# A change to a kernel

A Trainium2 kernel in Tile. Each change is traced through the code before it is run; then its result is given, and at the end why.

## The inputs

From the reference program:

~~~python
D_MODEL = 1024
BATCH = 1
SEQ = 1024
DEPTH = 1
D_MIX = 1024
HG_HEADS = 4
HG_KDIM = 128
HG_VDIM = 128
HG_WIDTH = HG_HEADS * HG_VDIM
HG_CHUNK = 64
SW_HEADS = 4
SW_HDIM = 64
SW_WIDTH = SW_HEADS * SW_HDIM
SW_PATTERNS = ((128, 1), (512, 4), (2048, 16))
SW_BLOCK = 128
RK_HEADS = 4
RK_HDIM = 64
RK_WIDTH = RK_HEADS * RK_HDIM
RK_DECAY_LORA = 64
RK_AAA_LORA = 64
RK_MV_LORA = 32
RK_GATE_LORA = 128
RK_GN_EPS = 64e-5
HG_IN = 4 * HG_WIDTH
SW_IN = 3 * SW_WIDTH
RK_IN = 3 * RK_WIDTH + RK_DECAY_LORA + RK_AAA_LORA + RK_GATE_LORA
N_IN = HG_IN + SW_IN + RK_IN
D_FF = 2816
CONV_W = 3
PLE_DIM = 256
NORM_EPS = 1e-6
kernel_name = 'hymba_style_hgrn2_dilated_rwkv7_hybrid'
~~~

The reference program's inputs, by name, type and shape:

~~~text
x: float32 [1, 1024, 1024]
p: float32 [1, 1, 1024, 256]
w_in: float32 [1, 1024, 3840]
w_out: float32 [1, 1024, 1024]
norm_mix_g: float32 [1, 1024]
norm_ffn_g: float32 [1, 1024]
norm_ple_g: float32 [1, 1024]
final_norm_g: float32 [1024]
hgrn_lower_bounds: float32 [1, 512]
hgrn_gnorm_g: float32 [1, 512]
rwkv_mu: float32 [1, 1024]
rwkv_w0: float32 [1, 256]
rwkv_w2: float32 [1, 64, 256]
rwkv_a0: float32 [1, 256]
rwkv_a2: float32 [1, 64, 256]
rwkv_g2: float32 [1, 128, 256]
rwkv_k_k: float32 [1, 256]
rwkv_k_a: float32 [1, 256]
rwkv_r_k: float32 [1, 4, 64]
rwkv_ln_w: float32 [1, 256]
rwkv_ln_b: float32 [1, 256]
rwkv_v0: float32 [0, 256]
rwkv_v1: float32 [0, 256, 32]
rwkv_v2: float32 [0, 32, 256]
ffn_up: float32 [1, 1024, 5632]
ffn_conv_w: float32 [1, 3, 5632]
ffn_conv_b: float32 [1, 5632]
ffn_down: float32 [1, 2816, 1024]
ple_proj: float32 [1, 256, 1024]
ple_gate: float32 [1, 1024, 1024]
~~~

## The kernel

This version passes the check below. Parts that the changes do not touch are left out, as marked.

~~~python
import math
from contextlib import ExitStack
from itertools import chain
import numpy as np
import concourse.bass as bass
import concourse.tile as tile
from concourse import mybir
F32 = mybir.dt.float32
F32R = mybir.dt.float32r
U8 = mybir.dt.uint8
AF = mybir.ActivationFunctionType
ALU = mybir.AluOpType
AX = mybir.AxisListType
PSUM = bass.MemoryType.PSUM
P = 128
T = 1024
HT = 512
ND = 8
NFF = 22
EPS = 1e-6
GN_EPS = 64e-5
EXP_M05 = math.exp(-0.5)
PC_MIX, PC_FFN, PC_PLE, PC_FIN = 0, 8, 16, 24
PC_LB, PC_GN, PC_MU = 32, 36, 40
PC_W0, PC_A0, PC_KK, PC_KA, PC_RK, PC_LNW, PC_LNB = 48, 50, 52, 54, 56, 58, 60
PC_CW, PC_CB = 62, 62 + 132
PC_LORA = PC_CB + 44
PC_G2 = PC_LORA + 256
NPC = PC_G2 + 256
CC_ID, CC_BONE, CC_MSK, CC_Q, CC_HG, CC_RU = 0, 128, 256, 512, 640, 640 + 9 * 128
NC0 = 640
NCC = CC_RU + 128
# ... lines 33 to 37 left out
    same = (pp // 64) == (ff // 64)
# ... lines 39 to 55 left out
def interleave(order, streams):
    live = dict(streams)
    while live:
        for s in order:
            if s in live and next(live[s], STOP) is STOP:
                del live[s]
def handover(a, b, steps=14):
    for _ in range(steps):
        next(a)
        yield
    for i, _ in enumerate(b):
        if i == 1:
            for _ in a:
                yield
        yield
STOP = object()
class Trunk:
    def __init__(self, tc, a, out, dbg=None, stop=None):
        self.tc, self.nc, self.a, self.out = tc, tc.nc, a, out
        self.dbg = dbg or {}
        self.stop = stop
        self.uid = 0
    def nm(self, s):
        self.uid += 1
        return f"{s}_{self.uid}"
    def load_w(self, src):
        nc = self.nc
        raw = self.wpool.tile([P, 1024], F32, tag="wraw", name=self.nm("wraw"), bufs=2)
        nc.sync.dma_start(raw, src)
        return self.split_w(raw)
    WB = 6
    def split2(self, src, eng):
        nc = self.nc
        hi = self.wpool.tile([P, HT], F32R, tag="whi", name=self.nm("whi"), bufs=self.WB)
        self.cast = nc.scalar.copy(hi, src).ins
        lo = self.wpool.tile([P, HT], F32R, tag="wlo", name=self.nm("wlo"), bufs=self.WB)
        eng.tensor_tensor(lo, src, hi.bitcast(F32), ALU.subtract)
        return hi, lo
    def split_w(self, raw):
        parts = []
        for b in (0, 1):
            self.uid += 1
            parts.append(self.split2(raw[:, b * HT:(b + 1) * HT], self.nc.gpsimd if self.uid % 2 else self.nc.vector))
        def w(k):
            hi, lo = parts[k // 4]
            s = slice((k % 4) * P, (k % 4 + 1) * P)
            return hi[:, s], lo[:, s]
        return w
    def mm3(self, ps, w, x, first, last, halves=(0, 1)):
        nc = self.nc
        (wh, wl), (xh, xl) = w, x
        for hf in halves:
            nc.tensor.matmul(ps[hf], wh, xh[hf], start=first, stop=False)
        for hf in halves:
            nc.tensor.matmul(ps[hf], wh, xl[hf], start=False, stop=False)
        for hf in halves:
            nc.tensor.matmul(ps[hf], wl, xh[hf], start=False, stop=last)
    def dense(self, ps, w, X, ks, halves=(0, 1)):
        ks = list(range(ks)) if isinstance(ks, int) else ks
        for k in ks:
            self.mm3(ps, w(k), X[k], k == ks[0], k == ks[-1], halves)
    def xall(self):
        X = [({}, {}) for _ in range(ND)]
        for h in (1, 0):
            for k in range(ND):
                X[k][0][h] = self.xpool[h].tile([P, HT], F32R, tag=f"xh{k}", name=self.nm("xh"), bufs=1)
                X[k][1][h] = self.xpool[h].tile([P, HT], F32R, tag=f"xl{k}", name=self.nm("xl"), bufs=1)
        return X
    def split_x(self, dst, hf, src, alt=0):
        nc = self.nc
        hi, lo = dst
        nc.scalar.copy(hi[hf], src)
        eng = nc.gpsimd if alt else nc.vector
        eng.tensor_tensor(lo[hf], src, hi[hf].bitcast(F32), ALU.subtract)
    def rstd_bcast(self, acc, scale, eps, mxp):
        nc = self.nc
        ps, pb = mxp if isinstance(mxp, (tuple, list)) else (mxp.tile([P, n], F32, tag="mx", name=self.nm("ps_ss")) for n in (4, HT))
        return self.rstd_spread(self.rstd(ps, (acc,), scale, eps), pb)
    def rstd(self, ps, accs, scale=1.0 / 1024, eps=EPS):
        nc = self.nc
        for i, acc in enumerate(accs):
            n = acc.shape[1] // P
            pi = ps[:, n * i:n * i + n]
            for tb in range(n):
                nc.tensor.matmul(pi[:, tb:tb + 1], acc[:, tb * P:(tb + 1) * P], self.ones, start=True, stop=True)
            r = self.spool.tile([P, n], F32, tag="rst", name=self.nm("rst"), bufs=2)
            if i == 0:
                nc.vector.tensor_scalar(r, pi, scale, eps, ALU.mult, ALU.add)
            else:
                nc.vector.scalar_tensor_tensor(r, pi, scale, rl, ALU.mult, ALU.add)
            rl = r
        r2 = self.spool.tile([P, n], F32, tag="rst2", name=self.nm("rst2"), bufs=2)
        nc.gpsimd.tensor_tensor(r2, r, self.mhalf[:, :n], ALU.pow)
        return r2
    def rstd_spread(self, r2, pb):
        nc = self.nc
        for tb in range(r2.shape[1]):
            nc.tensor.matmul(pb[:, tb * P:(tb + 1) * P], r2[:, tb:tb + 1].broadcast_to([P, P]), self.ident,
                             start=True, stop=True, is_transpose=True)
        return pb
    def spread2(self, pb, r, n):
        for tb in range(n):
            for h in (0, 1):
                self.nc.tensor.matmul(pb[64 * h:64 * h + 64, tb * P:(tb + 1) * P],
                                      r[:, 2 * tb + h:2 * tb + h + 1].broadcast_to([P, 64]), self.ident,
                                      start=True, stop=True)
    def sq_acc(self, acc, src, first):
        nc = self.nc
        if first:
            nc.scalar.activation(acc, src, AF.Square)
        else:
            t = self.spool.tile([P, HT], F32, tag="sqt", name=self.nm("sqt"), bufs=2)
            nc.scalar.activation(t, src, AF.Square)
            nc.vector.tensor_tensor(acc, acc, t, ALU.add)
    def norm_apply(self, pb, h, g0, hf, X, pool=None):
        nc = self.nc
        for k in range(ND):
            t = (pool or self.spool).tile([P, HT], F32, tag="sqt", name=self.nm("nrm"), bufs=4 if pool else 2)
            nc.vector.scalar_tensor_tensor(t, h(k), self.par[:, g0 + k:g0 + k + 1], pb, ALU.mult, ALU.mult)
            self.split_x(X[k], hf, t, alt=k % 2)
    def build(self):
        tc, nc = self.tc, self.nc
        with ExitStack() as st:
            e = st.enter_context
            self.cpool = e(tc.tile_pool(name="const", bufs=1))
            self.spool = e(tc.tile_pool(name="small", bufs=2))
            self.wpool = e(tc.tile_pool(name="w", bufs=2))
            self.zpool = e(tc.tile_pool(name="z", bufs=1, space=bass.MemoryType.DRAM))
# ... lines 184 to 190 left out
            with tc.tile_pool(name="keep", bufs=1) as keep:
# ... lines 192 to 194 left out
            e(self.pool("edge", side="right")).tile([P, 40], F32, name="edge")
# ... lines 196 to 200 left out
            self.pxp = emb.enter_context(self.pool("px", side="right"))
            pb = self.phase_out(hp, mix[0], emb)
            self.ffn_norm(1, pb)
            psm.close()
            for n, ks in (("p6", range(4)), ("p5", range(4, ND))):
                self.TX[n] = [[self.xpool[1].tile([P, HT], F32R, tag=f"x{c}{k}", name=f"t{n}{c}{k}", bufs=1) for c in "hl"]
# ... lines 207 to 215 left out
    def pool(self, name, **kw):
        return self.tc.tile_pool(name=name, reuse_waits="tile", **{"bufs": 1, **kw})
    def slot(self, s):
        return self.slots.tile([P, T], F32, tag="slot", name=self.nm(s), bufs=self.NSLOT)
    def setup(self):
        nc = self.nc
        cp = self.cpool
        self.par = cp.tile([P, NPC], F32, name="par")
        self.cst = cp.tile([P, NC0], F32, name="cst")
# ... lines 225 to 228 left out
        self.cmask = cp.tile([P, NCC - NC0], U8, name="cmask")
        self.umask = self.cmask[:, CC_RU - NC0:CC_RU - NC0 + P]
        few = cp.tile([P, 8], F32, name="few")
# ... lines 232 to 236 left out
        self.mhalf = cp.tile([P, 16], F32, name="mhalf")
        nc.vector.memset(self.mhalf, -0.5)
        self.omm = cp.tile([P, 8], F32, name="omm")
    def load_params(self):
        nc = self.nc
        nc.sync.dma_start(self.cst, self.a["cst"][:, :NC0])
        nc.gpsimd.dma_start(self.par[:, PC_LORA:], self.a["par"][:, PC_LORA:])
        nc.gpsimd.tensor_scalar(self.omm, self.par[:, PC_MU:PC_MU + 8], -1.0, 1.0, ALU.mult, ALU.add)
    def load_masks(self, tp):
        t = tp.tile([P, NCC - NC0], F32, name="ctmp")
        self.nc.gpsimd.dma_start(t, self.a["cst"][:, NC0:])
        self.nc.gpsimd.tensor_copy(self.cmask, t)
    def hgmask(self, l):
        o = CC_HG - NC0 + l * P
        return self.cmask[:, o:o + P]
    def proj(self, j):
        ps = self.early.pop(j, None)
        if ps is None:
            w = self.load_w(self.a["w_in"][j])
            ps = self.dps.tile([P, T], F32, tag="dp", name=self.nm("dp"))
            self.dense({0: ps[:, :HT], 1: ps[:, HT:]}, w, self.X, ND)
        return ps
    def scale(self, ps, r):
        self.nc.vector.tensor_tensor(ps, ps, r, ALU.mult)
    def phase_mix(self):
        nc, tc = self.nc, self.tc
        self.mix_norm()
        with tc.tile_pool(name="slots", bufs=1) as slots:
# ... lines 265 to 269 left out
        with tc.tile_pool(name="hg", bufs=1) as slots, tc.tile_pool(name="sw", bufs=1) as sp:
# ... lines 271 to 273 left out
            self.swmask = sp.tile([P, T], F32, name="swmask")
            nc.scalar.dma_start(self.swmask, self.a["swm"])
            A = handover(self.hgrn_head(0), self.hgrn_head(2))
            B = handover(self.hgrn_head(1), self.hgrn_head(3))
# ... lines 278 to 281 left out
    TURNS = [i * 33 // 22 for i in range(23)]
    def mix_norm(self):
        nc = self.nc
        X = self.xall()
        self.X = X
        self.R = self.keep.tile([P, T], F32, name="rstd")
# ... lines 288 to 291 left out
        with self.tc.tile_pool(name="st", bufs=1) as sp:
            dummy = sp.tile([P, 1], F32, name="dummy")
            nc.scalar.activation(dummy, self.ones, AF.Square)
            nc.sync.dma_start(self.par[:, :PC_LORA], self.a["par"][:, :PC_LORA])
            xs = [[sp.tile([P, 2, HT], F32, name=f"x{k}_{hf}") for k in range(4)] for hf in (0, 1)]
            xT = self.a["xT"].rearrange("(a two) p t -> a p two t", two=2)
            raws = {}
            for hf, sl in enumerate(halves):
                raws[hf] = self.wpool.tile([P, 1024], F32, tag="wraw", name=self.nm("wraw"), bufs=2)
# ... lines 301 to 305 left out
            self.early = {j: self.dps.tile([P, T], F32, tag="dp", name=self.nm("dp")) for j in (0, 1)}
            self.early[2] = ps0.tile([P, T], F32, name="dp2")
            for hf, sl in enumerate(halves):
                acc = sp.tile([P, HT], F32, tag="sacc", name=self.nm("acc"), bufs=2)
                for k in range(ND):
                    x = xs[hf][k // 2][:, k % 2, :]
                    hi, lo = X[k][0][hf], X[k][1][hf]
                    nc.scalar.activation(hi, x, AF.Copy, scale=g[:, k:k + 1])
                    nc.vector.scalar_tensor_tensor(lo, x, g[:, k:k + 1], hi.bitcast(F32), ALU.mult, ALU.subtract)
                    for j in (0, 1):
                        self.mm3({hf: self.early[j][:, sl]}, w[j](k), X[k], k == 0, k == ND - 1, (hf,))
                    t = sp.tile([P, HT], F32, tag="ssq", name=self.nm("ssq"), bufs=4) if k else acc
# ... lines 318 to 320 left out
                pb = self.rstd_bcast(acc, 1.0 / 1024, EPS, [ps0.tile([P, n], F32, tag="n", name=self.nm("ps_ss"), bufs=2)
                                                            for n in (4, HT)])
                nc.scalar.copy(self.R[:, sl], pb)
                if hf == 0:
                    w[2] = self.load_w(self.a["w_in"][2])
                self.dense({hf: self.early[2][:, sl]}, w[2], X, ND, halves=(hf,))
    def project_rest(self, js):
        nc = self.nc
        for j in js:
            ps = self.proj(j)
            t = self.keep.tile([P, T], F32, tag="zst", name=self.nm("zst"), bufs=2)
# ... lines 332 to 337 left out
            d = self.zpool.tile([P, T], F32, tag=f"z{j}", name=f"z{j}")
            nc.sync.dma_start(d, t)
            self.z[j] = d
    def finish(self, kind, dst, src, r):
        if kind == 2:
            self.nc.vector.tensor_tensor(dst, src, r, ALU.mult)
        else:
            self.scale(src, r)
            self.nc.scalar.activation(dst, src, AF.Sigmoid)
        if kind in (1, 3):
            self.nc.vector.tensor_tensor(dst, dst, src, ALU.mult)
    def project_late(self, js):
        nc = self.nc
        for j in js:
            w = self.load_w(self.a["w_in"][j])
            t = self.keep.tile([P, T], F32, tag="zst", name=self.nm("zst"), bufs=2)
            d = self.zpool.tile([P, T], F32, tag=f"z{j}", name=f"z{j}")
            kind = (j - 8) % 4 if j < 24 else 2
            turn = j < 24 and kind < 3
            for hf in (0, 1):
                ps = self.mxp.tile([P, HT], F32, tag="mx", name=self.nm("zp"))
# ... lines 359 to 369 left out
    def zload(self, j, pool_slot, eng=None):
        t = pool_slot("zl")
        (eng or self.nc.sync).dma_start(t, self.z[j])
        return t
    def mix_in(self, j, ti, name, slot=None):
        nc = self.nc
        ps = self.proj(j)
        self.scale(ps, self.R)
        t = (slot or self.slot)(name)
        nc.scalar.activation(t, ps, AF.Copy, scale=self.omm[:, ti:ti + 1])
        nc.vector.scalar_tensor_tensor(t[:, 1:], ps[:, :T - 1], self.par[:, PC_MU + ti:PC_MU + ti + 1],
                                       t[:, 1:], ALU.mult, ALU.add)
        return t
    def rwkv(self):
# ... lines 384 to 390 left out
        for p in (0, 1):
            d = {}
            with tc.tile_pool(name=f"pre{p}", bufs=1) as tp:
# ... lines 394 to 396 left out
            with tc.tile_pool(name=f"rk{p}", bufs=1) as rp:
# ... lines 398 to 405 left out
    FILL = (6, 4, 4, 4)
    def rwkv_prep(self, p, tp, lt, d):
        nc, par = self.nc, self.par
        def tr(name):
            return tp.tile([P, T], F32, tag="tr", name=self.nm(name), bufs=8)
        def col(c):
            return par[:, c + p:c + p + 1]
# ... lines 413 to 419 left out
        nc.scalar.activation(sq, k, AF.Square, scale=col(PC_KK))
        pss = mxp.tile([P, 16], F32, tag="mx", name=self.nm("kks"))
        for tb in range(8):
            nc.tensor.matmul(pss[:, 2 * tb:2 * tb + 2], sq[:, tb * P:(tb + 1) * P], self.bone2, start=True, stop=True)
        r1 = self.spool.tile([P, 16], F32, tag="kr1", name=self.nm("kr1"), bufs=1)
        nc.vector.tensor_scalar(r1, pss, 1e-24, None, ALU.max)
        r2 = self.spool.tile([P, 16], F32, tag="kr2", name=self.nm("kr2"), bufs=1)
        nc.gpsimd.tensor_tensor(r2, r1, self.mhalf, ALU.pow)
        w, a = tr("w"), tr("a")
        for hf in (0, 1):
            sl = slice(hf * HT, (hf + 1) * HT)
            ps = mxp.tile([P, HT], F32, tag="mx", name=self.nm("lo"))
            nc.tensor.matmul(ps, par[0:64, PC_LORA + p * P:PC_LORA + (p + 1) * P], lt[0:64, sl], start=True, stop=True)
            nc.scalar.activation(w[:, sl], ps, AF.Sigmoid, bias=col(PC_W0))
            ps = mxp.tile([P, HT], F32, tag="mx", name=self.nm("lo"))
            nc.tensor.matmul(ps, par[64:128, PC_LORA + p * P:PC_LORA + (p + 1) * P], lt[64:128, sl], start=True, stop=True)
            nc.scalar.activation(a[:, sl], ps, AF.Sigmoid, bias=col(PC_A0))
        nc.scalar.activation(w, w, AF.Exp, scale=-EXP_M05)
# ... lines 438 to 452 left out
        for hf in (0, 1):
            sl = slice(hf * HT, (hf + 1) * HT)
            pb = mxp.tile([P, HT], F32, tag="mx", name=self.nm("kkb"))
            self.spread2(pb, r2[:, 8 * hf:8 * hf + 8], 4)
            nc.vector.scalar_tensor_tensor(kkn[:, sl], k[:, sl], col(PC_KK), pb, ALU.mult, ALU.mult)
        ar = self.slots.tile([P, 16, 2, 64], F32, tag="rk_ar", name=self.nm("ar"), bufs=1)
        def c3(t):
            return t.rearrange("p (c i) -> p c i", i=64)
        g3, kk3 = c3(gam), c3(kkn)
        be, kh = self.slot("bhat"), self.slot("khat")
# ... lines 463 to 473 left out
        gC = self.spool.tile([P, 16], F32, tag="gC", name=self.nm("gC"), bufs=1)
# ... lines 475 to 478 left out
        for hf in (0, 1):
            sl = slice(hf * HT, (hf + 1) * HT)
            pb = mxp.tile([P, HT], F32, tag="mx", name=self.nm("bon"))
# ... lines 482 to 484 left out
    def block_diag(self, pool, name, src, eng):
        if (pool, name) not in self.bd:
            t = pool.tile([P, 4, 2, 64], F32, tag=name, name=self.nm(name), bufs=1)
            self.nc.gpsimd.memset(t, 0.0)
            self.bd[(pool, name)] = t
        t = self.bd[(pool, name)]
        for h in (0, 1):
            q = slice(64 * h, 64 * h + 64)
            (eng.copy if eng is self.nc.scalar else eng.tensor_copy)(t[q, :, h, :], src[q])
        return t
    QUADS = tuple((slice(64 * h, 64 * h + 64), 64 * h) for h in (0, 1))
    def by_head(self, out, *terms):
        for i, (w, o, x) in enumerate(terms):
            for q, c in self.QUADS:
                self.nc.tensor.matmul(out[q], w[q, o + c:o + c + 64], x[q], start=i == 0, stop=i == len(terms) - 1)
    def rwkv_scores(self, p, tp, d):
# ... lines 501 to 504 left out
        for g in range(4):
            cs = slice(4 * g, 4 * g + 4)
            ps = mxp.tile([P, 4, 64], F32, tag="mx", name=self.nm("sc"))
# ... lines 508 to 512 left out
    def rwkv_inverse(self, p, tp, d):
        nc = self.nc
        zs = self.zpool.tile([P, T], F32, tag=f"scz{p}", name=f"scz{p}")
        nc.sync.dma_start(zs, d["sc"].rearrange("p c i -> p (c i)"))
        At = tp.tile([64, 32, 32], F32, tag="tr", name=self.nm("At"), bufs=8)
# ... lines 518 to 522 left out
        Tb = tp.tile([64, 32, 32], F32, tag="tr", name=self.nm("Tb"), bufs=8)
        nc.gpsimd.memset(Tb, 0.0)
        nc.gpsimd.memset(Tb.rearrange("p a b -> p (a b)")[:, 0:1024:33], 1.0)
        tmp = tp.tile([64, 1024], F32, tag="tr", name=self.nm("Tt"), bufs=8)
# ... lines 527 to 532 left out
        Ub = tp.tile([64, 32, 32], F32, tag="tr", name=self.nm("Ub"), bufs=8)
        nc.vector.tensor_copy(Ub, Tb.rearrange("p i c -> p c i"))
        for nm, t, q in (("T", Tb, nc.sync), ("U", Ub, nc.scalar)):
            z = self.zpool.tile([64, T], F32, tag=f"{nm}z{p}", name=f"{nm}z{p}")
            q.dma_start(z, t.rearrange("p i c -> p (i c)"))
            c = self.slots.tile([P, 16, 32], F32, tag=f"rk_{nm}", name=self.nm("Tc"), bufs=1)
# ... lines 539 to 542 left out
    def rwkv_main(self, p, rp, sg, d):
        y = self.slot("y")
        y3 = y.rearrange("p (c v) -> p c v", v=64)
        S = None
        d.update(y=y, y3=y3)
        for g in range(4):
            S = self.rwkv_group(p, g, rp, d, y3, S)
            if g == 2:
                self.rwkv_norm(p, sg, d, 0)()
    def rwkv_norm(self, p, sg, d, hf):
        nc, mxp, par = self.nc, self.mxp, self.par
        y, y3 = d["y"], d["y3"]
        def col(c):
            return par[:, c + p:c + p + 1]
        sl, cs = slice(hf * HT, (hf + 1) * HT), slice(8 * hf, 8 * hf + 8)
        y, y3 = y[:, sl], y3[:, cs, :]
        if hf == 0:
            d["o"] = self.keep.tile([P, T], F32, tag="oc", name=self.nm("oc"), bufs=2)
        o = d["o"][:, sl]
        mean = self.spool.tile([P, 8], F32, tag="kr1", name=self.nm("gnm"), bufs=1)
# ... lines 563 to 566 left out
        var = self.spool.tile([P, 8], F32, tag="kr2", name=self.nm("gnv"), bufs=1)
        nc.vector.tensor_reduce(var, o.rearrange("p (c v) -> p c v", v=64), AX.X, ALU.add)
        nc.vector.tensor_scalar(var, var, 1.0 / 64, GN_EPS, ALU.mult, ALU.add)
        rs = self.spool.tile([P, 8], F32, tag="kr3", name=self.nm("gnr"), bufs=1)
        nc.gpsimd.tensor_tensor(rs, var, self.mhalf[:, :8], ALU.pow)
        nc.vector.tensor_tensor(y3, y3, rs.unsqueeze(2).broadcast_to([P, 8, 64]), ALU.mult)
        def finish():
            pt = mxp.tile([P, HT], F32, tag="mx", name=self.nm("yt"))
            for c in range(4):
                nc.tensor.transpose(pt[:, c * P:(c + 1) * P], y[:, c * P:(c + 1) * P], self.ident)
            nc.vector.tensor_scalar(o, pt, col(PC_LNW), col(PC_LNB), ALU.mult, ALU.add)
            nc.vector.tensor_tensor(o, o, d["bv"][:, sl], ALU.add)
            pg = mxp.tile([P, HT], F32, tag="mx", name=self.nm("pg"))
            nc.tensor.matmul(pg, par[:, PC_G2 + p * P:PC_G2 + (p + 1) * P], sg[:, sl], start=True, stop=True)
            nc.vector.tensor_tensor(o, o, pg, ALU.mult)
            if hf:
                self.o[6 + p] = d["o"]
                self.dump(f"o{6 + p}", d["o"])
        return finish
    def dump(self, name, t):
        if name in self.dbg:
            self.nc.sync.dma_start(self.dbg[name], t)
    def rwkv_group(self, p, g, rp, d, y3, S):
# ... lines 590 to 592 left out
        def c3(t):
            return t.rearrange("p (c i) -> p c i", i=64)[:, cs, :]
        def rt(name, shape, bufs=1):
            return rp.tile(shape, F32, tag=name, name=self.nm(name), bufs=bufs)
# ... lines 597 to 605 left out
        add = self.bd[(rp, "add")]
# ... lines 607 to 611 left out
        RB = rt("rb", [P, 4, 256])
        Kt = rt("kt", [P, 4, P])
        Vt = rt("vt", [P, 4, 64])
        for src, dst in ((abf, Xr[:, :, 0:128]), (bbf, RB[:, :, 128:256]), (kbf, Kt)):
            pt = mxp.tile([P, 4, P], F32, tag="mx", name=self.nm("pt"))
# ... lines 617 to 619 left out
        pt = mxp.tile([P, 2, P], F32, tag="mx", name=self.nm("pt"))
# ... lines 621 to 627 left out
        AB = rt("ABt", [P, 4, P])
        AK = rt("AKt", [P, 4, P])
        RK = rt("RKt", [P, 4, P])
        def spread(dst, src, m, eng):
            eng.tensor_tensor(dst.rearrange("p u (h i) -> p u h i", i=64),
                              src.unsqueeze(2).broadcast_to([P, 4, 2, 64]),
                              msk[:, m, :, :].unsqueeze(1).broadcast_to([P, 4, 2, 64]), ALU.mult)
# ... lines 635 to 641 left out
        Y = rt("Y", [P, 4, P])
        py = mxp.tile([P, 4, P], F32, tag="mx", name=self.nm("py"))
# ... lines 644 to 646 left out
        ps = mxp.tile([P, 4, 64], F32, tag="mx", name=self.nm("sc"))
        for u in range(4):
            for q, _ in self.QUADS:
                nc.tensor.matmul(ps[q, u, :], c3(d["be"])[q, u, :], ar[q, 4 * g + u, 1, :], start=True, stop=True)
        spread(RB[:, :, 0:128], ps, 1, nc.vector)
        ps = mxp.tile([P, 4, 2, 64], F32, tag="mx", name=self.nm("sc"))
# ... lines 653 to 657 left out
        pu = mxp.tile([P, 4, P], F32, tag="mx", name=self.nm("pu"))
# ... lines 659 to 661 left out
        pk = mxp.tile([P, 4, 64], F32, tag="mx", name=self.nm("pk"))
# ... lines 663 to 665 left out
        X = rt("X", [P, 4, 192])
        for hh in (0, 1):
            px = mxp.tile([P, 2, 192], F32, tag="mx", name=self.nm("px"))
# ... lines 669 to 671 left out
        GM = rt("GM", [P, 4, 256])
        addf = add.rearrange("p u a h i -> p u (a h i)")
        for hh in (0, 1):
            pg = mxp.tile([P, 2, 256], F32, tag="mx", name=self.nm("pgm"))
# ... lines 676 to 678 left out
        N = rt("N", [P, 4, 64])
        pn = mxp.tile([P, 4, 64], F32, tag="mx", name=self.nm("pn"))
# ... lines 681 to 683 left out
        py = mxp.tile([P, 4, 64], F32, tag="mx", name=self.nm("pyo"))
        for u in range(4):
# ... lines 686 to 690 left out
            elif c < 15:
                Sn = rt("S", [P, 64], bufs=3)
                pS = mxp.tile([P, 64], F32, tag="mx", name=self.nm("pS"))
# ... lines 694 to 697 left out
            S = Sn
# ... lines 699 to 704 left out
    def hgrn_setup(self):
# ... lines 706 to 708 left out
        e = sp.tile([P, 4], F32, tag="lbe", name="lbe", bufs=1)
        nc.vector.tensor_tensor(e, lb, lb, ALU.subtract)
        nc.scalar.activation(e, e, AF.Exp)
        s = sp.tile([P, 4], F32, tag="lbs", name="lbs", bufs=1)
        nc.vector.reciprocal(s, e)
        nc.vector.tensor_tensor(s, s, e, ALU.mult)
        self.lb = self.cpool.tile([P, 4], F32, name="lb")
        nc.vector.tensor_tensor(self.lb, s, s, ALU.subtract)
        self.olb = self.cpool.tile([P, 4], F32, name="olb")
        nc.vector.tensor_scalar(self.olb, self.lb, -1.0, 1.0, ALU.mult, ALU.add)
    def hgrn_head(self, h):
        nc, mxp, par, spool = self.nc, self.mxp, self.par, self.spool
        j0 = 8 + 4 * h
        def view(t, off, *dims):
            return bass.AP(t.tensor, t.offset + off, [t.ap[0], *dims])
# ... lines 724 to 733 left out
        S = self.slot("hS")
        nc.gpsimd.memset(S[:, HT:], 0.0)
        S3 = [S[:, a:a + HT].rearrange("p (c i) -> p c i", i=P) for a in (0, HT)]
        def mask(l):
            return self.hgmask(l).unsqueeze(1).broadcast_to([P, 4, P])
# ... lines 739 to 741 left out
        for i in (0, 1):
            sc = mxp.tile([P, 4, P], F32, tag="mx", name=self.nm("hsc"))
# ... lines 744 to 747 left out
        def blocks(l):
            n = 1 << (l - 1)
            return n, HT // n, ([HT + n, 2], [2 * n, 256 // n], [1, n])
        def keys(l):
            n, nb, half = blocks(l)
            ks = spool.tile([P, HT], F32, tag="sqt", name=self.nm("ks"), bufs=2)
            nc.scalar.copy(view(ks, 0, [n, 2], [2 * n, nb // 2], [1, n]), view(k, 0, *half))
            return ks
        ks = keys(1)
        yield
        for l in range(1, 8):
            n, nb, half = blocks(l)
            qq = view(qt, 0, *half)
            sc = mxp.tile([P, 4, P], F32, tag="mx", name=self.nm("hsc"))
# ... lines 762 to 780 left out
        V = self.slot("hV")
        for hf in (0, 1):
            pt = mxp.tile([P, HT], F32, tag="mx", name=self.nm("vt"))
# ... lines 784 to 787 left out
        for hf in (0, 1):
            pt = mxp.tile([P, HT], F32, tag="mx", name=self.nm("vt"))
# ... lines 790 to 793 left out
        st = self.slot("hst")
        def at(cc, swap=False):
            c = (4 + cc if cc < 4 else 7 - cc) ^ (4 if swap else 0)
            return slice(c * P, (c + 1) * P)
        for hf in (0, 1):
            pk = mxp.tile([P, 4, P], F32, tag="mx", name=self.nm("hkv"))
# ... lines 800 to 817 left out
        for hf in (0, 1):
            po = mxp.tile([P, 4, P], F32, tag="mx", name=self.nm("hpo"))
# ... lines 820 to 830 left out
        ss = spool.tile([P, 8], F32, tag="hss", name=self.nm("hss"))
        nc.vector.tensor_reduce(ss, sq.rearrange("p (c v) -> p c v", v=P), AX.X, ALU.add)
        nc.vector.tensor_scalar(ss, ss, 1.0 / P, EPS, ALU.mult, ALU.add)
        rs = spool.tile([P, 8], F32, tag="hrs", name=self.nm("hrs"))
# ... lines 835 to 838 left out
        for hf in (0, 1):
            sl = slice((1 - hf) * HT, (2 - hf) * HT)
            pt = mxp.tile([P, HT], F32, tag="mx", name=self.nm("vt"))
# ... lines 842 to 869 left out
    def swa_load(self, sp, p):
        d = {"p": p}
        for i, n in enumerate("qkv"):
            d[n] = self.zload(24 + 3 * p + i, lambda n: sp.tile([P, T], F32, tag="sslot", name=self.nm(n), bufs=4),
                              self.nc.gpsimd)
        return d
    def swa_values_in(self, d):
        nc, vc = self.nc, d["v"]
        V = self.sp.tile([P, T], F32, tag="sslot", name=self.nm("sV"), bufs=4)
        for hf in (0, 1):
            pt = self.mxp.tile([P, HT], F32, tag="mx", name=self.nm("vt"))
            for c in range(4):
                nc.tensor.transpose(pt[:, c * P:(c + 1) * P], vc[:, hf * HT + c * P:hf * HT + (c + 1) * P], self.ident)
            nc.scalar.copy(V[:, hf * HT:(hf + 1) * HT], pt)
        d["V"] = V.rearrange("p (b c) -> p b c", c=P)
    HEADS = slice(0, 64), slice(64, 128)
    def swa_scores(self, sp, d, qb):
        nc = self.nc
        qi, nk = qb % 4, (qb + 1) * P
        if qi == 0:
            d["den"] = sp.tile([P, 16], F32, tag="sden", name=self.nm("sden"), bufs=2)
        den = d["den"]
        pq = [self.dps.tile([P, T], F32, tag="dp", name=self.nm("swq")) for _ in self.HEADS]
# ... lines 893 to 897 left out
        for h in (0, 1):
            lg = sp.tile([P, T], F32, tag="lg", name=self.nm("lg"), bufs=4)
# ... lines 900 to 907 left out
    def swa_turn(self, sp, qb, den, lgs):
        nc, nk, pT = self.nc, (qb + 1) * P, []
        for lg in lgs:
            t = sp.tile([P, T], F32, tag="pT", name=self.nm("pT"), bufs=2)
            pT.append(t)
            for b in range(0, nk, HT):
                w = min(HT, nk - b)
                pt = self.mxp.tile([P, HT], F32, tag="mx", name=self.nm("swt"))
                for kb in range(w // P):
                    nc.tensor.transpose(pt[:, kb * P:(kb + 1) * P], lg[:, b + kb * P:b + (kb + 1) * P], self.ident)
                (nc.vector.tensor_copy if b else nc.scalar.copy)(t[:, b:b + w], pt[:, :w])
        return qb, den, pT
    def swa_values(self, sp, d, qb, den, pT):
        nc = self.nc
        if qb == 0:
            d["o"] = self.keep.tile([P, T], F32, tag="zst", name=self.nm("ob"), bufs=2)
        o = d["o"]
        po = self.mxp.tile([P, P], F32, tag="mx", name=self.nm("swo"))
# ... lines 926 to 932 left out
    def swa_out(self, d, qb, o, den):
        nc, k = self.nc, 4 + d["p"]
        pd = self.mxp.tile([P, HT], F32, tag="mx", name=self.nm("swd"))
        self.spread2(pd, den, 4)
        os = slice((qb - 3) * P, (qb + 1) * P)
        nc.vector.tensor_tensor(o[:, os], o[:, os], pd, ALU.mult)
        if qb == 7:
            self.o[k] = o
            self.dump(f"o{k}", o)
            self.o_split(k)
    def o_split(self, k):
        if self.O is None:
            self.done.append(k)
            return
        for hf in (0, 1):
            self.split_x(self.O[k], hf, self.o[k][:, hf * HT:(hf + 1) * HT], alt=hf)
    def phase_out(self, hp, x0, emb):
        nc = self.nc
        self.h = [hp.tile([P, T], F32, name=f"h{k}") for k in range(ND)]
        self.hd = [[self.zpool.tile([P, HT], F32, tag=f"hd{k}_{hf}", name=f"hd{k}_{hf}") for hf in (0, 1)] for k in range(ND)]
        for k in range(ND):
            nc.scalar.dma_start(self.h[k], self.a["xT"][k])
        acc = hp.tile([P, HT], F32, name="acc")
        turns = [(0, (0, 1)), (1, (0, 1)), *((m, (0,)) for m in range(2, ND)), *((m, (1,)) for m in range(2, ND))]
        ws = [self.load_w(self.a["w_out"][m]) for m, _ in turns[:2]]
        def rows(m, halves):
            ps = self.dps.tile([P, T], F32, tag="dp", name=self.nm("dp"))
# ... lines 960 to 974 left out
        pb = self.rstd_bcast(acc, 1.0 / 1024, EPS, self.mxp)
# ... lines 976 to 979 left out
        self.ped = [self.zpool.tile([P, T], F32, tag=f"pe{m}", name=f"pe{m}") for m in range(ND)]
# ... lines 981 to 992 left out
        pb = self.rstd_bcast(acc, 1.0 / 1024, EPS, self.mxp)
        self.ffn_first()
        for m in range(5):
            self.embed(m, pw, px, self.dps.tile([P, T], F32, tag="dp", name=self.nm("dp")))
        self.pe_in = (pw, px)
        return pb
    def embed(self, m, pw, px, ps):
        s = slice(m * P, (m + 1) * P)
        for k in (0, 1):
            (wh, wl), (xh, xl) = pw[k], px[k]
            self.mm3({0: ps[:, :HT], 1: ps[:, HT:]}, (wh[:, s], wl[:, s]),
                     ({0: xh[:, :HT], 1: xh[:, HT:]}, {0: xl[:, :HT], 1: xl[:, HT:]}), k == 0, k == 1)
        t = self.wpool.tile([P, T], F32, tag="wraw", name=self.nm("pst"), bufs=2)
        self.nc.scalar.copy(t, ps)
        self.nc.scalar.dma_start(self.ped[m], t)
    def tile16(self, i, dt):
        return self.t16.tile([P, HT], dt, tag=f"t{i}", name=self.nm(f"t{i}"), bufs=1)
    def pe_load(self, raws, dst, pool, src, k):
        raw = raws.tile([P, T], F32, tag="praw", name=self.nm("praw"), bufs=2)
        self.nc.sync.dma_start(raw, self.a[src][k])
        hi, lo = (pool.tile([P, T], F32R, name=self.nm(n)) for n in ("peh", "pel"))
        for c in (slice(0, HT), slice(HT, T)):
            self.nc.scalar.copy(hi[:, c], raw[:, c])
            self.nc.vector.tensor_tensor(lo[:, c], raw[:, c], hi[:, c].bitcast(F32), ALU.subtract)
        dst.append((hi, lo))
    def mul(self, *jobs):
        nc = self.nc
        for k in range(4):
            s = slice(k * P, (k + 1) * P)
            for part in range(3):
                for ps, w, X, start in jobs:
                    nc.tensor.matmul(ps, w[part == 2][:, s], X[k][part == 1], start=start and k == part == 0,
                                     stop=k == 3 and part == 2, skip_group_check=not start)
    def banks(self, tag):
        return self.fps.tile([P, T], F32, tag=tag, name=self.nm("b" + tag), bufs=2)
    def load_up(self, j):
        t = self.ep.tile([P, T], F32, tag="raw", name=self.nm("raw"), bufs=4)
        self.nc.sync.dma_start(t, self.a["ffn_up"][j])
        return t
    def op_tiles(self, pool, *names):
        for n in names:
            self.TX[n] = [[pool.tile([P, HT], F32R, name=f"t{n}{p}{k}") for p in "hl"] for k in range(4)]
    def op_split(self, n, k, src):
        hi, lo = self.TX[n][k]
        self.nc.scalar.copy(hi, src)
        self.nc.vector.tensor_tensor(lo, src, hi.bitcast(F32), ALU.subtract)
    def ffn_norm(self, hf, pb):
        def steps():
            for k in (0, 1, 2, 3, 4, 5, 6, 7) if hf == 0 else (0, 4, 1, 5, 2, 6, 3, 7):
                t = self.h[k][:, hf * HT:(hf + 1) * HT]
                self.nc.vector.scalar_tensor_tensor(t, t, self.par[:, PC_FFN + k:PC_FFN + k + 1], pb, ALU.mult, ALU.mult)
                if hf == 0:
                    self.op_split("p2" if k >= 4 else "p1", k % 4, t)
                yield
        return steps() if hf == 0 else list(steps())
    def ffn_first(self):
        self.units = [{"f": f} for f in range(NFF)]
        for d in self.units[:2]:
            d["raw"], d["rav"] = self.load_up(d["f"]), self.load_up(NFF + d["f"])
        for d in self.units[:2]:
            d["w1"] = self.split2(d["raw"][:, :HT], self.nc.vector)
    def ffn_operands(self, hs, up, emb):
        nc, h = self.nc, self.h
        V, G = nc.vector, nc.gpsimd
# ... lines 1057 to 1062 left out
        def t4(k):
            V.scalar_tensor_tensor(B21[k], us[k], -1.0, B21[k], ALU.mult, ALU.subtract)
        for k in range(4):
            V.tensor_tensor(B11[k], B11[k], B12[k], ALU.subtract)
            us[k] = self.spool.tile([P, HT], F32, tag="sqt", name=self.nm("nu"), bufs=2)
# ... lines 1068 to 1094 left out
    def keep_first(self, d):
        d["e"] = self.ep.tile([P, HT], F32, tag="e", name=self.nm("e"), bufs=2)
        self.nc.scalar.copy(d["e"], d["G"][:, :HT])
    def phase_up(self):
        nc, par, ep, cv, TX = self.nc, self.par, self.ep, self.cv, self.TX
        V, G = nc.vector, nc.gpsimd
        NK = NFF // 2
        self.gz = {n: [self.zpool.tile([P, HT], F32, tag=f"g{n}{k}", name=f"g{n}{k}") for k in range(NK)]
                   for n in ("b11", "b21", "b22", "t7", "u", "t4", "t5")}
        ncw = self.cpool.tile([P, 3 * NFF], F32, name="ncw")
# ... lines 1105 to 1107 left out
        def sums(d):
            a11, a12 = d["raw"][:, :HT], d["raw"][:, HT:]
            a21, a22 = d["rav"][:, :HT], d["rav"][:, HT:]
            s7 = ep.tile([P, HT], F32, tag="s7", name=self.nm("s7"), bufs=1)
            V.tensor_tensor(s7, a11, a21, ALU.add)
            s6 = ep.tile([P, HT], F32, tag="s6", name=self.nm("s6"), bufs=2)
            V.tensor_tensor(s6, s7, a22, ALU.add)
            V.tensor_tensor(a21, a21, a22, ALU.add)
            d["s"] = {"3": s6, "4": a22, "5": a21, "6": s6, "7": s7, "2": a12}
        def w(d, n):
            if n == "3":
                V.tensor_tensor(d["s"]["3"], d["s"]["3"], d["s"]["2"], ALU.add)
            return self.split2(d["s"][n], V if n in "7" else G)
        def unit(d, prev):
# ... lines 1122 to 1139 left out
            if new:
                d["G"] = self.banks("g")
                jobs.append((d["G"][:, :HT], ws["1"], TX["p1"], True))
            if jobs:
                self.mul(*jobs)
# ... lines 1145 to 1149 left out
            if "V" not in d:
                d["V"] = self.banks("v")
            jobs = [(d["V"][:, :HT], ws["6"], TX["p6"], True)]
            if prev:
                jobs.append((prev["V"][:, :HT], ws["4"], TX["p4"], False))
            self.mul(*jobs)
            d["v"] = cv.tile([P, HT], F32, tag="v", name=self.nm("v"), bufs=2)
            V.tensor_tensor(d["v"], d["e"], d["V"][:, :HT], ALU.add)
            if prev:
                V.tensor_tensor(prev["V"][:, :HT], prev["V"][:, :HT], prev["e"], ALU.add)
                conv(prev, 1)
                gate(prev)
            jobs = [(d["G"][:, HT:], ws["5"], TX["p5"], True)]
            if new:
                jobs.append((d["G"][:, :HT], ws["2"], TX["p2"], False))
            self.mul(*jobs)
            x = cv.tile([P, HT], F32, tag="x", name=self.nm("x"), bufs=1)
            V.tensor_tensor(x, d["e"], d["G"][:, HT:], ALU.add)
            self.mul((d["V"][:, :HT], ws["7"], TX["p7"], False))
            V.tensor_tensor(d["V"][:, HT:], x, d["V"][:, :HT], ALU.add)
        def conv(d, part):
# ... lines 1171 to 1173 left out
            t = cv.tile([P, T], F32, tag="cg" if part == 0 else "ct", name=self.nm("ct"), bufs=2 - part)
            cw = [ncw[:, i * NFF + f:i * NFF + f + 1] if part else par[:, PC_CW + i * 44 + j:PC_CW + i * 44 + j + 1]
                  for i in range(3)]
            nc.scalar.activation(t, u, AF.Identity, bias=par[:, PC_CB + j:PC_CB + j + 1], scale=cw[2])
            V.scalar_tensor_tensor(t[:, 1:], u[:, :T - 1], cw[1], t[:, 1:], ALU.mult, ALU.add)
            V.scalar_tensor_tensor(t[:, 2:], u[:, :T - 2], cw[0], t[:, 2:], ALU.mult, ALU.add)
# ... lines 1180 to 1182 left out
        def gate(d):
# ... lines 1184 to 1194 left out
            t5, u, t4 = (cv.tile([P, HT], F32, tag=n, name=self.nm(n)) for n in ("t5", "u", "t4"))
# ... lines 1196 to 1206 left out
        ws = {n: w(prev, n) for n in "34"}
        self.mul((prev["G"][:, HT:], ws["3"], TX["p3"], False))
        V.tensor_tensor(prev["G"][:, HT:], prev["G"][:, HT:], prev["v"], ALU.add)
        conv(prev, 0)
        self.mul((prev["V"][:, :HT], ws["4"], TX["p4"], False))
        V.tensor_tensor(prev["V"][:, :HT], prev["V"][:, :HT], prev["e"], ALU.add)
        conv(prev, 1)
        gate(prev)
    def phase_down(self, ple):
        nc = self.nc
        V, G = nc.vector, nc.gpsimd
        NK = NFF // 2
# ... lines 1219 to 1221 left out
        h0 = [hp[0].tile([P, HT], F32, name=f"h2_{k}_0") for k in range(4)]
        h1 = self.h1 = [hp[0].tile([P, 2, HT], F32, name=f"h2_{k}_1") for k in range(2)]
        wst = self.wst = ple.enter_context(self.pool("ws", side="right"))
        xs = [self.tile16(i, F32) for i in range(6)]
        S = {k: self.tile16(6 + k, F32) for k in (0, 1)}
# ... lines 1227 to 1229 left out
        for k in range(2, NK):
            S[k] = xl.tile([P, HT], F32, name=f"sr{k}")
        hp.append(ple.enter_context(self.pool("h3")))
        h0 += [hp[1].tile([P, HT], F32, name=f"h2_{k}_0") for k in range(4, ND)]
        h1 += [hp[1].tile([P, 2, HT], F32, name=f"h2_{k}_1") for k in range(2, 4)]
        h = [[h0[k], h1[k // 2][:, k % 2, :]] for k in range(ND)]
        W1 = [wa.tile([P, HT], F32, name=f"wa{k}") for k in range(NK)]
        W2 = [wa.tile([P, HT], F32, name=f"wb{k}") for k in range(NK)]
        def block(k, r, c):
            return wd[2 * k + c - 1][:, (r - 1) * HT:r * HT]
        def op_p1(k):
            nc.sync.dma_start(S[k], block(k, 1, 1))
            return S[k]
        def op_p7(k):
            nc.sync.dma_start(W1[k], block(k, 2, 1))
            V.tensor_tensor(S[k], S[k], W1[k], ALU.add)
            return S[k]
        def op_p6(k):
            nc.sync.dma_start(W2[k], block(k, 2, 2))
            V.tensor_tensor(S[k], S[k], W2[k], ALU.add)
            return S[k]
        def op_p5(k):
            V.tensor_tensor(W1[k], W1[k], W2[k], ALU.add)
            return W1[k]
        def op_p4(k):
            return W2[k]
        def op_p2(k):
            t = wst.tile([P, HT], F32, tag="ws", name=self.nm("ws"), bufs=4)
            nc.sync.dma_start(t, block(k, 1, 2))
            V.tensor_tensor(S[k], S[k], t, ALU.add)
            return t
        def op_p3(k):
            return S[k]
        self.ix = 0
        def run(op, z, hook={}):
            bs = [self.banks(n) for n in "gv"]
            ps = [b[:, c:c + HT] for b in bs for c in (0, HT)]
            for k in range(NK):
# ... lines 1268 to 1276 left out
                wt = self.split2(op(k), V)
                nc.scalar.copy(xh, x)
                V.tensor_tensor(xl, x, xh.bitcast(F32), ALU.subtract)
                for part in range(3):
# ... lines 1281 to 1285 left out
        def into(ps, *where):
            def one(t, m, op):
                return lambda: V.tensor_tensor(t, t, ps[m], op)
            todo.extend(one(h[4 * (r - 1) + m][c - 1], m, op) for m in range(4) for r, c, op in where)
        def reload(i):
            def go():
                for k in (2 * i, 2 * i + 1):
                    for hf in (0, 1):
                        nc.sync.dma_start(h[k][hf], self.hd[k][hf])
            return go
        ADD, SUB = ALU.add, ALU.subtract
# ... lines 1297 to 1307 left out
        for hf in (0, 1):
            for k in range(ND):
                for i in (0, 1):
                    self.X[k][i][hf] = xp[hf].tile([P, HT], F32R, name=self.nm("xh"))
        into(run(op_p3, "b22", {4: lambda: list(self.ple_norm(0))}), (1, 2, ADD))
        for go in todo:
            go()
    def ple_norm(self, hf):
        acc = self.wst.tile([P, HT], F32, tag="ws", name=self.nm("acc"), bufs=4)
        for i, m in enumerate((4, 5, 6, 7, 0, 1, 2, 3)):
            self.sq_acc(acc, self.h[m][hf], i == 0)
        yield
        b = self.banks("g")
        r = self.rstd(b[:, 0:4], (acc,))
        yield
        self.norm_apply(self.rstd_spread(r, b[:, HT:]), lambda k: self.h[k][hf], PC_PLE, hf, self.X)
    def phase_ple(self, ple):
        nc = self.nc
        V = nc.vector
        pp = ple.enter_context(self.pool("ple"))
        shared = 3
        Q = 256
        def first_half(acc):
            b = self.banks("g")
            r = self.rstd(b[:, 0:4], (acc,))
            yield
            pb = self.rstd_spread(r, b[:, HT:])
            for m in range(ND):
                t = pp.tile([P, HT], F32, tag="ot", name=self.nm("ot"), bufs=3)
                V.scalar_tensor_tensor(t, self.h[m][0], self.par[:, PC_FIN + m:PC_FIN + m + 1], pb, ALU.mult, ALU.mult)
                (nc.sync if m % 2 else nc.scalar).dma_start(self.out[m][:, :HT], t)
        def quarter(c, accs):
            q = slice(c * Q, (c + 1) * Q)
            b = self.banks("vg"[c])
            r = self.rstd(b[:, 0:4], [a[:, q] for a in accs])
            yield
            b2 = self.banks("vg"[1 - c])
            pb = self.rstd_spread(r, b2[:, HT:HT + Q])
            pc = self.spool.tile([P, Q], F32, tag="sqt", name=self.nm("pc"), bufs=2)
            nc.scalar.copy(pc, self.rstd_spread(r, b2[:, :Q]))
            for m in (4, 5, 0, 6, 7, 1, 3, 2):
                if m == 6:
                    yield
                t = self.h[m][1][:, q]
                if m < shared:
                    nc.gpsimd.tensor_tensor(t, t, pc, ALU.mult)
                else:
                    V.scalar_tensor_tensor(t, t, self.par[:, PC_FIN + m:PC_FIN + m + 1], pb, ALU.mult, ALU.mult)
                if m in (5, 7, 1, 2):
                    k = m // 2
                    o = self.out[2 * k:2 * k + 2].rearrange("m p t -> p m t")
                    (nc.scalar if c and k % 2 else nc.sync).dma_start(o[:, :, HT + c * Q:HT + (c + 1) * Q], self.h1[k][:, :, q])
        def gate(m, hf, ps, t, pe, q=slice(0, HT)):
            hm = self.h[m][hf]
            nc.scalar.activation(t[:, q], ps, AF.Sigmoid)
            V.tensor_tensor(t[:, q], t[:, q], pe[:, q], ALU.mult)
            V.tensor_tensor(hm[:, q], hm[:, q], t[:, q], ALU.add)
        side = self.ple_norm(1)
        for hf in (0, 1):
            sl = slice(hf * HT, (hf + 1) * HT)
            acc = pp.tile([P, HT], F32, tag="acc", name=self.nm("acc")) if hf == 0 else \
                self.wst.tile([P, HT], F32, tag="ws", name=self.nm("acc"), bufs=4)
            for m in range(ND):
                w = self.load_w(self.a["ple_gate"][m])
                pe = pp.tile([P, HT], F32, tag="pe", name=self.nm("pe"), bufs=3)
                nc.sync.dma_start(pe, self.ped[m][:, sl])
                pair = self.banks("vg"[m % 2])
                ps = pair[:, :HT]
                t = pp.tile([P, HT], F32, tag="gt", name=self.nm("gt"), bufs=2)
                if hf and m == ND - 1:
# ... lines 1378 to 1381 left out
                if hf and m < shared:
                    hm = self.h[m][hf]
                    nc.scalar.activation(hm, hm, AF.Copy, scale=self.par[:, PC_FIN + m:PC_FIN + m + 1])
                if m in ((1, 2) if hf else (0, 2, 3)):
                    next(side, None)
            if hf == 0:
                side = first_half(acc)
        sq = self.spool.tile([P, HT], F32, tag="sqt", name=self.nm("sqt"), bufs=2)
        def part(c, ks):
            q = slice(c * Q, (c + 1) * Q)
            for k in ks:
                self.mm3({1: pair[:, c * HT:c * HT + Q]}, w(k), [{1: x[1][:, q]} for x in self.X[k]], k == 0, k == ND - 1, (1,))
        def rest(c):
            q = slice(c * Q, (c + 1) * Q)
            gate(ND - 1, 1, pair[:, c * HT:c * HT + Q], t, pe, q)
            return nc.scalar.activation(sq[:, q], self.h[ND - 1][1][:, q], AF.Square).ins
        part(0, range(ND))
        part(1, range(6))
        square = rest(0)
        ends = [quarter(c, (acc, sq)) for c in (0, 1)]
        next(ends[0])
        part(1, range(6, ND))
        with self.tc.issue_after(square):
            rest(1)
        for e in ends:
            next(e)
        for e in ends:
            list(e)
HG, SW, RK = 0, 2048, 2816
def in_blocks():
    b = [RK + 768, RK + 896]
    for p in (0, 1):
        b += [RK + 256 + p * P, RK + p * P, RK + 512 + p * P]
    for h in range(4):
        b += [HG + 512 + h * P, HG + h * P, HG + 1024 + h * P, HG + 1536 + h * P]
    for p in (0, 1):
        b += [SW + p * P, SW + 256 + p * P, SW + 512 + p * P]
    return b
def col_blocks(w, starts):
    kt = w.shape[0] // P
    w4 = w.reshape(kt, P, w.shape[1])
    return np.ascontiguousarray(np.stack(
        [w4[:, :, s:s + P].transpose(1, 0, 2).reshape(P, kt * P) for s in starts]))
def lay_out(inp):
    f = {k: np.asarray(v) for k, v in inp.items()}
    def cols(v):
        return v.reshape(-1, P).T
# ... lines 1429 to 1449 left out
def kernel(**inputs):
    import concourse.bacc as _bacc
    from concourse.bass_utils import run_bass_kernel_spmd as _run
    nc = _bacc.Bacc("TRN2", target_bir_lowering=False, num_devices=1, dynamic_dma_scratch_size=8192)
    arrays, args = {}, {}
    for name, v in lay_out(inputs).items():
        arrays[f"in_{name}_dram"] = v
        args[name] = nc.dram_tensor(f"in_{name}_dram", v.shape, mybir.dt.from_np(v.dtype), kind="ExternalInput").ap()
    out = nc.dram_tensor("out_0_dram", (ND, P, T), F32, kind="ExternalOutput").ap()
# ... lines 1459 to 1464 left out
~~~

## The check

Each version is built for the chip and then run in the instruction-level simulator with its race detector on. The run must end, and the outputs must be finite and agree with the reference within bounds. A version can fail by a data race, a semaphore race, a deadlock, NaN or inf, wrong values, a read of memory that it has not written, or a refusal by the build. The simulator fills memory that was never written with NaN and refuses most reads of bytes that still belong to an earlier tile. Tile gives a tile its slot at its first write; tiles of one tag take their slots in the order in which the code first writes them, while other ready work may be reordered; a deadlock over slots is found when the kernel is built.

## Change 1, to the kernel above

~~~diff
--- before.py
+++ after.py
@@ -131,9 +131,14 @@
         nc = self.nc
         ps, pb = mxp if isinstance(mxp, (tuple, list)) else (mxp.tile([P, n], F32, tag="mx", name=self.nm("ps_ss")) for n in (4, HT))
         return self.rstd_spread(self.rstd(ps, (acc,), scale, eps), pb)
-    def rstd(self, ps, accs, scale=1.0 / 1024, eps=EPS):
+    def rstd(self, ps, accs, scale=1.0 / 1024, eps=EPS, wait=False):
+        steps = self.rstd_steps(ps, accs, scale, eps)
+        return steps if wait else list(steps)[-1]
+    def rstd_steps(self, ps, accs, scale, eps):
         nc = self.nc
         for i, acc in enumerate(accs):
+            if i:
+                yield
             n = acc.shape[1] // P
             pi = ps[:, n * i:n * i + n]
             for tb in range(n):
@@ -146,7 +151,7 @@
             rl = r
         r2 = self.spool.tile([P, n], F32, tag="rst2", name=self.nm("rst2"), bufs=2)
         nc.gpsimd.tensor_tensor(r2, r, self.mhalf[:, :n], ALU.pow)
-        return r2
+        yield r2
     def rstd_spread(self, r2, pb):
         nc = self.nc
         for tb in range(r2.shape[1]):
@@ -1339,12 +1344,15 @@
         def quarter(c, accs):
             q = slice(c * Q, (c + 1) * Q)
             b = self.banks("vg"[c])
-            r = self.rstd(b[:, 0:4], [a[:, q] for a in accs])
+            r = self.rstd(b[:, 0:4], [a[:, q] for a in accs], wait=True)
+            next(r)
+            yield
+            r = list(r)[0]
             yield
             b2 = self.banks("vg"[1 - c])
             pb = self.rstd_spread(r, b2[:, HT:HT + Q])
             pc = self.spool.tile([P, Q], F32, tag="sqt", name=self.nm("pc"), bufs=2)
-            nc.scalar.copy(pc, self.rstd_spread(r, b2[:, :Q]))
+            nc.scalar.copy(pc, self.rstd_spread(r, b2[:, :Q]) if c else pb)
             for m in (4, 5, 0, 6, 7, 1, 3, 2):
                 if m == 6:
                     yield
@@ -1399,12 +1407,15 @@
         part(1, range(6))
         square = rest(0)
         ends = [quarter(c, (acc, sq)) for c in (0, 1)]
+        for e in ends:
+            next(e)
         next(ends[0])
         part(1, range(6, ND))
         with self.tc.issue_after(square):
             rest(1)
-        for e in ends:
-            next(e)
+        next(ends[0])
+        next(ends[1])
+        next(ends[1])
         for e in ends:
             list(e)
 HG, SW, RK = 0, 2048, 2816
~~~

### Trace

1. The diff, hunk by hunk.
   - `rstd` gains `wait=False`. Its body moves into the generator `rstd_steps`, which yields once before each term after the first and ends with `yield r2`. Touched: spool tags `rst` (bufs=2) and `rst2` (bufs=2), and PSUM columns `ps[:, n*i:n*i+n]`.
   - `quarter` now runs the first term, yields, runs the second term with the pow, and yields again. For c = 0, `pc` is copied from `pb` rather than from a second spread into `b2[:, :Q]`.
   - The tail of `phase_ple` steps both quarters once, then `ends[0]`, then `part`/`rest(1)`, then `ends[0]` once and `ends[1]` twice. Touched: fps tags `v` and `g`, `sqt`, `rst`, `rst2`.

2. Do the other callers of `rstd` still get the right tile? With `wait` false, `list(steps)[-1]` exhausts the generator. For `accs = (acc,)` the loop runs only i = 0, `if i: yield` never fires, and the list is `[r2]`. `rstd_bcast`, `ple_norm` and `first_half` therefore get `r2` with the same instruction order as before. This closes at `yield r2`.

3. Does `quarter` pick the right value? `accs` has two entries, `acc[:, q]` and `sq[:, q]`. `next(r)` runs i = 0 (matmuls over `acc`, then `tensor_scalar`) and stops at the yield for i = 1. After the outer yield, `list(r)` resumes with i = 1, then the pow, then `yield r2`, so the list is `[r2]` and index 0 is the tile. The local `rl` survives the suspension because it belongs to the generator frame. The Python is sound.

4. The traced order in the tail, worked by hand. Let A be quarter 0 and B quarter 1.
   - `for e in ends: next(e)`: A takes `banks("v")`, matmuls on `acc[:, 0:256]` (n = 2), and writes rst tile A0. B takes `banks("g")`, matmuls on `acc[:, 256:512]`, and writes rst tile B0.
   - `next(ends[0])`: matmuls on `sq[:, 0:256]`; `scalar_tensor_tensor(r, pi, scale, rl, ...)` writes rst tile A1 and reads A0; the pow reads A1 and writes rst2; yield.
   - `part(1, range(6, ND))`, then `rest(1)`.
   - `next(ends[0])`: b2 on tag `g`, the spread, `pc`, and m = 4, 5, 0.
   - `next(ends[1])`: matmuls on `sq[:, 256:512]`; rst tile B1 is written reading B0; the pow. A further `next(ends[1])`: b2 on tag `v`, the spreads, `pc`, and the first multiplies.
   - Last, both are exhausted.

5. Is the data of each term ready at its new place? B's first term needs only `acc`, the sum that excludes the m = 7 square, which goes to `sq`. The lines that fill `acc` are partly left out, but the old A term read the same tile at about this place. `sq[:, 0:256]` is written by `rest(0)` before A1. `sq[:, 256:512]` is written by `rest(1)` before B's second term. No unwritten read appears.

6. PSUM slots. Tag `g` has two slots. The pairs at m = 5 and m = 7 are `"vg"[1]`, hence `g`. B's `b` comes next and takes the m = 5 slot, whose gate is already issued. A's b2 on `g` then needs the m = 7 pair's slot, freed by `rest(1)`, which is written ahead of it. Tag `v`: the m = 4 and m = 6 pairs, then A's `b` in m = 4's slot, then B's b2 in m = 6's slot. No PSUM tile waits on a later instruction.

7. Tag `sqt`, bufs=2. `sq` holds one slot and A's `pc` the other. B's `pc` needs a third allocation, and `sq` is last read by B's second-term matmuls, which come before it. It closes. The source of A's `pc` is now `pb`, `b2[:, 512:768]`, filled by `rstd_spread(r, b2[:, HT:HT + Q])`. It holds the same [P, 256] values as the removed spread. ScalarE and VectorE both read that bank, which would collide if unordered (the Trainium skill's "PSUM — Partial Sum Buffer" page counts read against read), but Tile serializes two engines on one bank of a tensor.

8. Tag `rst`: `r = self.spool.tile([P, n], F32, tag="rst", ..., bufs=2)`. Can two slots serve the new interleaving? The first writes now come in the order A0, B0, A1, B1.
   - In the old order they were A0, A1, B0, B1. A0 took slot 0 and A1 slot 1. The A1 write finished with A0, so B0 reused slot 0. The pow finished with A1, so B1 reused slot 1. Two slots were exactly enough.
   - In the new order A0 takes slot 0 and B0 takes slot 1, once earlier users such as `first_half`'s single `rst` are done.
   - A1 is the third tile and its first write is the `scalar_tensor_tensor`. It needs slot 0 or slot 1 free.
   - Slot 0 is freed only after every accessor of A0. Its last accessor is this same instruction, through `rl`, so the instruction waits for its own completion.
   - Slot 1 is freed only after every accessor of B0. Its last accessor is B's second `scalar_tensor_tensor`, which writes B1. B1 belongs to the same tag and is written after A1, so it cannot pass A1.

9. Could a reordering escape this? Hoisting the B1 write ahead would break the order of first writes within a tag. Even then B1 would itself be a third tile with A0 and B0 live, and its writer reads B0. Could A0's write be delayed past B0? A0 comes first in the tag, and A1 needs A0 anyway. No schedule frees a slot. `rst2` and `kr1`/`kr2` are separate tags and lend no room.

10. Do later places matter? `with self.tc.issue_after(square)` around `rest(1)` only adds edges after `square`, which was issued in `rest(0)`, and makes no cycle. The final `list(e)` calls drain multiplies and stores. Operand legality is unchanged: the pow on GpSimd reads only SBUF tiles, and the copy of `pb` is ScalarE reading fp32 PSUM.

11. Weighing. The generators, data readiness, PSUM tags, `sqt` and the shared spread all close. One fault remains: tag `rst` needs three live tiles with two slots at quarter 0's second term. It does not depend on timing, and it is met when the build assigns slots, before any value is computed. The forecast is a deadlock over slots found by the build.

Verdict before the run: it deadlocks (chance of passing: 4 in 100).

### Result

The version deadlocked.

~~~text
DeadlockException: Deadlock detected!
Tile rst_2317_12794 (needed by I-12795, InstTensorScalarPtr from kernel.py::150) is waiting for a slot of tag 'rst' of pool 'small' (bufs=2); all of that tag's slots are held by rst_2314_12785, rst_2316_12790.
If the tiles on a line above must be live at the same time, raise bufs= for their tag or give some of them another tag.
  line 1470, in kernel: with tile.TileContext(nc) as tc:
~~~

## Trying a fix

Step 8 of the trace found this fault: the waiting `rst_2317` is quarter 0's second-term tile, and the holders `rst_2314` and `rst_2316` are the two first-term tiles. A repair must supply a third `rst` slot, since the interleaving itself is the change's purpose.

~~~diff
--- before.py
+++ after.py
@@ -144,5 +144,5 @@
             for tb in range(n):
                 nc.tensor.matmul(pi[:, tb:tb + 1], acc[:, tb * P:(tb + 1) * P], self.ones, start=True, stop=True)
-            r = self.spool.tile([P, n], F32, tag="rst", name=self.nm("rst"), bufs=2)
+            r = self.spool.tile([P, n], F32, tag="rst", name=self.nm("rst"), bufs=3)
             if i == 0:
                 nc.vector.tensor_scalar(r, pi, scale, eps, ALU.mult, ALU.add)
~~~

Quarter 0's second tile takes the third slot. Its write is the last use of quarter 0's first tile, so quarter 1's second tile finds that slot free; three suffice. The new cost is one more [P, 4] tile in pool `small`, 16 bytes of data per partition before padding, which matters only if SBUF is nearly full. The `g`, `v`, `sqt` and `rst2` slots close on a recount, so a second hidden fault is unlikely. Chance of passing: 88 in 100.

The patched version was refused by the build.

~~~text
ValueError: Not enough space for pool "px" with 16 kb per partition, max_allocated=0 in MemoryType.SB. There was 15.96875 kb per partition left
  Pool allocated at kernel.py:206
  line 1471, in kernel: Trunk(tc, args, out).build()
  line 183, in build: with ExitStack() as st:
~~~

### A second try, on top of the first

The first try's cause stands, but its patch fell short on space: the third slot cost SBUF that the kernel does not have. Pool `px` asks for 16 kb per partition and 15.96875 kb is left, so 0.03125 kb is missing, which is 32 bytes, what one padded [P, 4] F32 tile would take. Pool `small` is open for the whole of `build`, so `px` pays for it though `rst` needs it only in the tail. A repair can keep `bufs=2` and still serve both quarters. The second term needs no tile of its own: `rl` is last read by the `scalar_tensor_tensor` that adds the second term, both terms have n = 2, and its output matches `rl` element by element. Writing that sum into `rl` leaves one `rst` tile per quarter.

~~~diff
--- before.py
+++ after.py
@@ -144,5 +144,5 @@
             for tb in range(n):
                 nc.tensor.matmul(pi[:, tb:tb + 1], acc[:, tb * P:(tb + 1) * P], self.ones, start=True, stop=True)
-            r = self.spool.tile([P, n], F32, tag="rst", name=self.nm("rst"), bufs=3)
+            r = rl if i else self.spool.tile([P, n], F32, tag="rst", name=self.nm("rst"), bufs=2)
             if i == 0:
                 nc.vector.tensor_scalar(r, pi, scale, eps, ALU.mult, ALU.add)
~~~

Only two `rst` tiles are now live, one per quarter, in two slots, and pool `small` returns to its earlier size, so `px` fits again. The new risk is the in-place add: one VectorE instruction reads and writes the same elements in the same order, as other printed lines do, and the pow follows it as an ordinary dependency. Single-term callers are unchanged. What remains is a fault in a later part that no build has yet reached. Chance of passing: 92 in 100.

The patched version passed the check.

The run confirms that two `rst` slots serve the interleaved quarters once the second term is added in place, and that pool `px` fits again; the patched version was not run on a chip. The patch cures the fault. The first try's sentence that a repair must supply a third `rst` slot was wrong: the interleaving stays and two slots are enough once the second term takes no tile. The patch gives up nothing of the change: in the code both first terms still come before either second term, and quarter 0 still copies from `pb`. The printed code shows no other place to mend.

## Why change 1 failed

The rule is that a tile takes its slot at its first write, and that tiles of one tag are first written in code order. It comes from the check's text. The slot is free again only after the tile's last use, and here the instruction that needed the third slot was itself the last use of quarter 0's first tile. Before the change each quarter ended both terms and its pow before the other began, which protected the allocation. A second rule cost the first try: a further slot must fit beside every pool open with it, and pool `small` stays open throughout `build`.

On a chip. The build stops while the instructions are being ordered, so no program exists and nothing reaches a chip.

The trace in hindsight. The forecast was right. Step 8 decided it by listing the order of the first writes, and step 9 closed the escape by reordering. Step 5 rested partly on left-out lines for how `acc` is filled, and said so. The failing version did not test the closures on PSUM slots, `sqt` and the shared spread in steps 6 and 7; the patched version ran those lines and passed, which bears them out.

To carry over. When a generator that takes a new tile per term is split so that two instances interleave, recount the live tiles of each shared tag in the new first-write order, including the old tile that the next writer still reads. Before adding a slot, see whether the new term can be written into the old tile, which needs that nothing reads the old value afterwards, since even a small slot can exceed the space left.
